# A change to a kernel

A Trainium2 kernel in raw Bass. Each change is traced through the code before it is run; then its result is given, and at the end why.

## The inputs

From the reference program:

~~~python
D_MODEL = 2048
BATCH = 1
SEQ = 512
DEPTH = 1
HEAD_DIM = 64
ATTN_HEADS = 16
ATTN_KV_HEADS = 4
ATTN_GROUP = ATTN_HEADS // ATTN_KV_HEADS
ATTN_WIDTH = ATTN_HEADS * HEAD_DIM
KV_WIDTH = ATTN_KV_HEADS * HEAD_DIM
WINDOW = 128
BLOCK = 128
RWKV_HEADS = 16
RWKV_HEAD_SIZE = 64
RWKV_WIDTH = RWKV_HEADS * RWKV_HEAD_SIZE
DECAY_RANK = 64
ICLR_RANK = 64
VRES_RANK = 32
GATE_RANK = 160
SHIFT_WIDTH = 3 * RWKV_WIDTH + DECAY_RANK + ICLR_RANK + GATE_RANK
FFN_HIDDEN = -(-8 * D_MODEL // (3 * 256)) * 256
IN_SPLITS = (ATTN_WIDTH, KV_WIDTH, KV_WIDTH, SHIFT_WIDTH, D_MODEL, D_MODEL)
N_IN = sum(IN_SPLITS)
NORM_EPS = 1e-5
LNX_EPS = 64e-5
kernel_name = 'hybrid_swa_sink_alibi_rwkv7_gated_swiglu'
_drawn_inputs = setup_inputs
def setup_inputs(seed: int = 0) -> dict:
    key = jax.random.key(seed)
    ks = jax.random.split(key, 32)
    L, D, C = DEPTH, D_MODEL, RWKV_WIDTH
    def nrm(k, shape, scale):
        return jax.random.normal(k, shape, jnp.float32) * scale
    def uni(k, shape, lo, hi):
        return jax.random.uniform(k, shape, jnp.float32, lo, hi)
    return {
        'x': nrm(ks[0], (BATCH, SEQ, D), 1.0),
        'norm_mix': 1.0 + nrm(ks[1], (L, D), 0.02),
        'norm_ffn': 1.0 + nrm(ks[2], (L, D), 0.02),
        'norm_final': 1.0 + nrm(ks[3], (D,), 0.02),
        'w_in': nrm(ks[4], (L, D, N_IN), D ** -0.5),
        'attn_sinks': nrm(ks[5], (L, ATTN_HEADS), 0.5),
        'tshift_mix': uni(ks[6], (L, SHIFT_WIDTH), 0.0, 1.0),
        'decay_up': nrm(ks[7], (L, DECAY_RANK, C), 0.1 * DECAY_RANK ** -0.5),
        'decay_bias': uni(ks[8], (L, C), -5.0, 1.0),
        'iclr_up': nrm(ks[9], (L, ICLR_RANK, C), 0.1 * ICLR_RANK ** -0.5),
        'iclr_bias': nrm(ks[10], (L, C), 0.1),
        'gate_up': nrm(ks[11], (L, GATE_RANK, C), GATE_RANK ** -0.5),
        'k_k': 0.85 + nrm(ks[12], (L, C), 0.05),
        'k_a': 1.0 + nrm(ks[13], (L, C), 0.05),
        'r_k': nrm(ks[14], (L, RWKV_HEADS, RWKV_HEAD_SIZE), 0.1),
        'lnx_w': 1.0 + nrm(ks[15], (L, C), 0.02),
        'lnx_b': nrm(ks[16], (L, C), 0.02),
        'vres_down': nrm(ks[17], (L - 1, D, VRES_RANK), D ** -0.5),
        'vres_mix': uni(ks[18], (L - 1, VRES_RANK), 0.0, 1.0),
        'vres_up': nrm(ks[19], (L - 1, VRES_RANK, C), VRES_RANK ** -0.5),
        'vres_bias': 1.0 + nrm(ks[20], (L - 1, C), 0.1),
        'w_branch_attn': nrm(ks[21], (L, ATTN_WIDTH, D), ATTN_WIDTH ** -0.5),
        'w_branch_rwkv': nrm(ks[22], (L, C, D), C ** -0.5),
        'w_out': nrm(ks[23], (L, D, D), D ** -0.5),
        'ffn_gate': nrm(ks[24], (L, D, FFN_HIDDEN), D ** -0.5),
        'ffn_up': nrm(ks[25], (L, D, FFN_HIDDEN), D ** -0.5),
        'ffn_down': nrm(ks[26], (L, FFN_HIDDEN, D), FFN_HIDDEN ** -0.5),
    }
def setup_inputs(seed=0):
    import zlib
    import numpy as np
    out = dict(_drawn_inputs(seed))
    spreads = {}
    factors = {'norm_mix': 4.288,
     'norm_ffn': 13.488,
     'norm_final': 25.405,
     'attn_sinks': 154.244,
     'decay_up': 22.786,
     'iclr_up': 4.41,
     'iclr_bias': 4.307,
     'k_k': 45.403,
     'k_a': 3.442,
     'lnx_w': 64.0,
     'lnx_b': 64.0}
    for name, (base, spread) in spreads.items():
        noise = np.random.default_rng([zlib.crc32(name.encode()), seed]).standard_normal(out[name].shape)
        drawn = base * np.exp(spread * noise) if base else spread * noise
        out[name] = __import__('jax').numpy.asarray(drawn.astype(out[name].dtype))
    for name, factor in factors.items():
        out[name] = (out[name] * factor).astype(out[name].dtype)
    return out
~~~

## The kernel

This version passes the check below. Parts that the changes do not touch are left out, as marked.

~~~python
import math
from contextlib import ExitStack
import numpy as np
import concourse.bass as bass
from concourse import mybir
P = 128
D_MODEL, T_SEQ = 2048, 512
KD = D_MODEL // P
HEADS, HD = 16, 64
KV_HEADS = 4
GROUP = HEADS // KV_HEADS
WIDTH = HEADS * HD
KV_WIDTH = KV_HEADS * HD
PAIRS = WIDTH // P
# ... lines 15 to 21 stand in the diff
DECAY_RANK, ICLR_RANK, GATE_RANK = 64, 64, 160
FFN_HIDDEN = -(-8 * D_MODEL // (3 * 256)) * 256
GROUPS_F = 4
FG = FFN_HIDDEN // P // GROUPS_F
NORM_EPS, LNX_EPS = 1e-5, 64e-5
# ... lines 27 to 41 left out
NCST = 10
UNITS = 2 * NB
ATT_FILL = ({"first": 0, "scores": 6, "probs": 4, "out": 2},
            {"first": 8, "scores": 2, "probs": 1, "out": 2})
FILL_TILE0 = (ATT_TILES, LOW0, RW0)
# ... lines 47 to 56 stand in the diff
    off += FFN0
    return g * FGRP + i * 2 + off, off % 2, g * (FGRP // 2) + i + off // 2
class Arena:
    def __init__(self, nc, at):
        self.nc, self.at = nc, at
    def __call__(self, name, shape, dt=mybir.dt.float32):
        size = int(np.prod(shape)) * (1 if dt == mybir.dt.uint8 else 4)
        t = self.nc.alloc_sbuf_tensor_at(name, [P] + list(shape), dt, offset=self.at)
        self.at += -(-size // 32) * 32
        return t
def build_layer(nc, xT, w_slots, w_ups, w_gu, w_down, norms, pair_cst, low_mu,
                sinks, consts, scan_lq, level_masks, att_cst, out):
    f32, f32r, u8 = mybir.dt.float32, mybir.dt.float32r, mybir.dt.uint8
    ALU, ACT = mybir.AluOpType, mybir.ActivationFunctionType
    AX = mybir.AxisListType.X
    MUL, ADD, SUB = ALU.mult, ALU.add, ALU.subtract
    V, A, PE = nc.vector, nc.scalar, nc.tensor
# ... lines 74 to 83 left out
    ident, ones, head_ones, head_mean, head_center = (cst[:, i, :] for i in range(5))
    norm_g = keep("norm_g", [3, KD])
    front = Arena(nc, keep.at)
# ... lines 87 to 92 left out
    start = Arena(nc, front.at)
# ... lines 94 to 96 left out
    qkv = Arena(nc, front.at)
# ... lines 98 to 100 left out
    vtok = [qkv(f"vtok{g}", [NB, P]) for g in range(STAGES)]
    assert qkv.at <= start.at
    att = Arena(nc, start.at)
# ... lines 104 to 110 left out
    rowmax, negmax, rowsum, sinkexp, rowinv = (
        [att(f"{n}{i}", [GROUP]) for i in range(2)]
        for n in ("rowmax", "negmax", "rowsum", "sinkexp", "rowinv"))
    rw = Arena(nc, front.at)
    scanlq = rw("scanlq", [T_SEQ + 3 * P])
# ... lines 116 to 123 stand in the diff
        rw(n, [T_SEQ]) for n in ("kkbuf", "kap", "tmp2", "gbuf", "bonus"))
    scratch_end = rw.at
    zq = rw("zq", [NB, 2, P])
    lq = rw("lq", [2, NB, 3, P])
    Lt = rw("Lt", [2, NB, P])
    Ln = rw("Ln", [2, NB, CHUNK])
# ... lines 130 to 136 stand in the diff
    gout = [rw(f"gout{i}", [T_SEQ]) for i in range(2)]
    back = Arena(nc, keep.at)
    M_hi, M_lo = back("M_hi", [KD, T_SEQ], f32r), back("M_lo", [KD, T_SEQ], f32r)
    late = Arena(nc, back.at)
    rstd = late("rstd", [T_SEQ])
# ... lines 142 to 149 left out
    ffn = Arena(nc, keep.at)
# ... lines 151 to 153 left out
    merged_end = keep.at + 2 * KD * T_SEQ * 4
# ... lines 155 to 157 left out
    assert ffn.at <= merged_end
    assert max(rw.at, att.at, early.at, late.at, fend.at) <= nc.sbuf_usable_end
    with ExitStack() as ctx:
        def sem(name):
            return ctx.enter_context(nc.semaphore(name))
        dense = [ctx.enter_context(nc.psum_tensor(f"dense{i}", [P, T_SEQ], f32)) for i in range(2)]
        R = [ctx.enter_context(nc.psum_tensor(f"work{i}", [P, T_SEQ], f32)) for i in range(6)]
        RX, RW, RP = (R[3], R[2]), R[4], (R[5], R[0])
        RL = (R[2], R[0])
# ... lines 167 to 190 left out
            sem("tok_done"), sem("tok_read"), sem("g_done"), sem("g_read"))
        xb_read = sem("xb_read")
        l_read = sem("l_read")
        ln_done, ln_read, lv_done, lv_read = (
            sem("ln_done"), sem("ln_read"), sem("lv_done"), sem("lv_read"))
# ... lines 196 to 201 stand in the diff
        y_done, y_ready = sem("y_done"), sem("y_ready")
        cen_done, cen_read = sem("cen_done"), sem("cen_read")
        var_done, var_read, var_root = sem("var_done"), sem("var_read"), sem("var_root")
        y_fin, y_stored = sem("y_fin"), sem("y_stored")
        gate_ready, gate_stored = sem("gate_ready"), [sem(f"gate_stored{s}") for s in range(2)]
# ... lines 207 to 223 left out
        heads = [slice(e * HD, e * HD + HD) for e in range(2)]
        assert HD == CHUNK
# ... lines 226 to 229 left out
        def by_block(ap):
            return ap.rearrange("p (t n) -> p t n", t=NB)
        def of_head(bank, e):
# ... lines 233 to 254 left out
        def _(sp):
# ... lines 256 to 295 left out
            sp.wait_ge(y_done, PAIRS)
            for h in range(PAIRS):
                end = min(2 * h + 2, KD - 1)
# ... lines 299 to 356 left out
        def _(pool):
            def low_part(ix, cols=SLOT):
                n, s, _ = ix
                pool.wait_ge(hi_ready, n + 1)
                nc.gpsimd.tensor_tensor(wlo[s][:, 0:cols], raw[s][:, 0:cols],
                                        whi[s][:, 0:cols].bitcast(f32), SUB).then_inc(lo_ready, 1)
# ... lines 363 to 392 left out
        def _(act):
            act.sem_inc(evacuated, 2)
            act.sem_inc(pt_read, 1)
            act.sem_inc(pv_read, 2)
            act.sem_inc(cen_read, 1)
            act.sem_inc(y_stored, 16)
            for s in range(2):
                act.sem_inc(gate_stored[s], 16)
                act.sem_inc(x2_stored[s], 16)
            def copy(dst, src, scale=1.0):
                return A.activation(dst, src, ACT.Copy, scale=scale)
            def split(ix, cols=SLOT):
# ... lines 405 to 408 left out
                copy(whi[s][:, 0:cols], raw[s][:, 0:cols]).then_inc(hi_ready, 1)
            act.wait_ge(norms_loaded, 16)
            def hi_part(k):
                act.wait_ge(x_loaded[k // 2], 16)
                copy(H_hi[:, k, :], X[:, k, :], norm_g[:, 0, k:k + 1]).then_inc(h_hi_ready, 1)
            def square(k):
                if k >= 4:
                    act.wait_ge(sq_used[k % 2], k // 2 - 1)
                A.activation(sq[k % 4][:], X[:, k, :], ACT.Square).then_inc(sq_ready, 1)
# ... lines 418 to 427 left out
            copy(kT[0][:], dense[0][:]).then_inc(evacuated, 1)
            split(index(0, 2, 2))
            act.wait_ge(tile_done, 2)
            copy(vT[0][:], dense[1][:]).then_inc(evacuated, 1)
            act.wait_ge(ms_ready, 1)
            A.activation(rstd1[:], rstd1[:], ACT.Sqrt).then_inc(rms_ready, 1)
            for n in range(1, ATT_TILES):
                split(index(0, 2, n + 2))
            for g in range(STAGES):
# ... lines 437 to 440 left out
                def exps(w):
# ... lines 442 to 447 left out
                    A.activation(sinkexp[w % 2][:], sinkexp[w % 2][:], ACT.Exp).then_inc(exp_done, 1)
                act.wait_ge(vt_done, g + 1)
                copy(vtok[g][:], by_block(R[0][:])).then_inc(vtok_ready, 1)
                exps(0)
                fill("first")
                for w in range(UNITS):
# ... lines 454 to 460 left out
                    copy(pT[:, 1, :], R[0][:]).then_inc(pt_read, 1)
# ... lines 462 to 474 left out
            A.activation(low[1][:], low[1][:], ACT.Sigmoid)
            A.activation(low[2][:], low[2][:], ACT.Sigmoid).then_inc(low_ready, 1)
            act.wait_ge(rw_loaded, 48)
            with act.Fori(0, PAIRS // 2) as i:
                for u in range(2):
# ... lines 480 to 483 left out
                    def gate_step(tile, k):
# ... lines 485 to 489 left out
                        A.activation(gout[tile % 2][:], gout[tile % 2][:], ACT.Sigmoid
# ... lines 491 to 498 left out
                    A.activation(grow[:], R[0][:], ACT.Sigmoid, bias=c[:, C_DB:C_DB + 1]
                                 ).then_inc(up_read, 1)
                    A.activation(icl[:], R[1][:], ACT.Sigmoid, bias=c[:, C_IB:C_IB + 1]
                                 ).then_inc(up_read, 1)
                    copy(gbuf[:], R[2][:]).then_inc(up_read, 1)
                    act.wait_ge(cum_ready, p + 1)
# ... lines 505 to 510 stand in the diff
                    front_tile(2)
                    fill("prep")
                    for bank, dst, count in ((R[1], btok, 1), (R[2], ktok, 2), (R[0], vtk, 3)):
                        act.wait_ge(tok_done, p * 3 + count)
                        copy(dst[:], by_block(bank[:])).then_inc(tok_read, 1)
                    fill("tok")
                    for w in range(2 * NB):
                        act.wait_ge(g_read, p * (2 * NB) + w + 1)
                        copy(Lt[:, w % 2, w // 2, :], g_bank(w)[:, 0:P]).then_inc(l_read, 1)
                    fill("solve")
# ... lines 521 to 528 stand in the diff
                        act.wait_ge(w1_done, p * LEVELS + level + 1)
                        copy(W1[:], R_half(RW)).then_inc(w1_read, 1)
                        act.wait_ge(x_done, p * LEVELS + level + 1)
                        for e in range(2):
                            done = copy(Xc[heads[e], :, heads[0]], of_head(RX[0], e))
# ... lines 534 to 548 stand in the diff
                    fill("u")
                    fill("state")
                    act.wait_ge(y_done, p + 1)
                    copy(csum[:], R[5][:]).then_inc(y_ready, 1)
                    fill("y")
                    act.wait_ge(cen_done, p + 1)
                    copy(kkbuf[:], R[0][:])
                    A.activation(tmp1[:], R[0][:], ACT.Square).then_inc(cen_read, 1)
                    fill("center")
                    act.wait_ge(var_read, p + 2)
                    A.activation(tmp2[:], tmp2[:], ACT.Sqrt).then_inc(var_root, 1)
            act.wait_ge(tile_done, MERGE0)
            for k in range(KD - 1):
                act.wait_ge(ystage_loaded[k // 2], 16)
                copy(H_hi[:, k, :], ystage[:, k, :]).then_inc(yb_hi, 1)
            act.wait_ge(y_fin, PAIRS)
            copy(H_hi[:, KD - 1, :], bonus[:]).then_inc(yb_hi, 1)
            with act.Fori(0, KD // 2) as i:
                for u in range(2):
# ... lines 568 to 570 left out
                    copy(tile_of(M_hi, m), mrg[u][:]).then_inc(m_hi_ready, 1)
            with act.Fori(0, KD // 2) as i:
                for u in range(2):
# ... lines 574 to 578 left out
                    A.activation(sqx[:], x2[u][:], ACT.Square).then_inc(x2sq_ready, 1)
                    copy(tile_of(H_hi, m), x2[u][:], norm_g[:, 1, bass.ds(m, 1)]).then_inc(x2_hi, 1)
            act.wait_ge(ms2_ready, 1)
            A.activation(rstd[:], rstd[:], ACT.Sqrt).then_inc(rms2_ready, 1)
            def hidden(g, t, cols):
                for u in range(2):
                    if u == 1:
                        hn = g * FG + t
                        act.wait_ge(gate_n_ready, hn + 1)
                        A.activation(gate_s[:], gate_n[:], ACT.Silu).then_inc(silu_ready, 1)
                    split(ffn_index(g, t, u + 2), cols)
                    if u == 1:
                        act.wait_ge(hid_ready, hn + 1)
                        copy(tile_of(G_hi, t), hid[:]).then_inc(g_hi_ready, 1)
            def last_square(m):
                act.wait_ge(fin_ready, m + 1)
                act.wait_ge(acc_ready, m + KD + 1)
                A.activation(fsq[:], tile_of(resid, m), ACT.Square).then_inc(fsq_ready, 1)
# ... lines 597 to 615 left out
            A.activation(rstd[:], rstd[:], ACT.Sqrt).then_inc(rms2_ready, 1)
        @block.vector
        def _(dve):
            dve.sem_inc(var_read, 1)
            dve.sem_inc(bank_read, 2)
            dve.sem_inc(acc_ready, 1)
            def fence():
                V.drain()
# ... lines 624 to 626 left out
            for k in range(KD):
                dve.wait_ge(h_hi_ready, k + 1)
                V.scalar_tensor_tensor(H_lo[:, k, :], X[:, k, :], norm_g[:, 0, k:k + 1],
                                       H_hi[:, k, :].bitcast(f32), MUL, SUB).then_inc(h_lo_ready, 1)
# ... lines 631 to 640 left out
            V.tensor_scalar(rstd1[:], R[0][:], 1.0 / D_MODEL, NORM_EPS, MUL, ADD).then_inc(ms_ready, 1)
# ... lines 642 to 647 left out
            def evacuate(dst, n, s):
                dve.wait_ge(tile_done, n + 1)
                V.tensor_tensor(dst, rstd1[:], dense[s][:], MUL).then_inc(evacuated, 1)
            def evacuate_qkv(g, j):
# ... lines 652 to 656 left out
                else:
                    dve.wait_ge(tile_done, n + 1)
                    V.scalar_tensor_tensor(qT[g][:, j - 2, :], dense[n % 2][:], HD ** -0.5, rstd1[:],
                                           MUL, MUL).then_inc(evacuated, 1)
            def shift(dst, mu, scratch=tmp1):
# ... lines 662 to 665 left out
                V.scalar_tensor_tensor(dst, scratch[:], mu, cur, MUL, ADD).then_inc(shifted, 1)
# ... lines 667 to 669 left out
            for g in range(STAGES):
# ... lines 671 to 679 left out
                def stats(w):
# ... lines 681 to 687 left out
                    for h in range(GROUP):
                        V.scalar_tensor_tensor(
# ... lines 690 to 692 left out
                            MUL, ADD)
                    fence()
                    V.tensor_reduce(rowmax[s][:], probs[s][:, :, k0:2 * BLOCK], AX, ALU.max)
                    fence()
                    sinks_e = sink[:, head0:head0 + GROUP]
                    V.tensor_tensor(rowmax[s][:], rowmax[s][:], sinks_e, ALU.max)
                    fence()
                    V.tensor_scalar(negmax[s][:], rowmax[s][:], -1.0, None, MUL)
                    V.tensor_tensor(sinkexp[s][:], sinks_e, rowmax[s][:], SUB).then_inc(stats_ready, 1)
                def normalise(w):
                    s = w % 2
                    dve.wait_ge(exp_done, g * UNITS + w + 1)
                    V.tensor_tensor(rowsum[s][:], rowsum[s][:], sinkexp[s][:], ADD)
                    fence()
                    V.reciprocal(rowinv[s][:], rowsum[s][:])
                    fence()
                    k0 = first_key(w % NB)
                    for h in range(GROUP):
                        p_h = probs[s][:, h, k0:2 * BLOCK]
                        last = V.tensor_scalar(p_h, p_h,
                                               rowinv[s][:, h:h + 1], None, MUL)
                    last.then_inc(probs_ready, 1)
                stats(0)
                fill("first")
                for w in range(UNITS):
                    normalise(w)
                    if w + 1 < UNITS:
                        stats(w + 1)
                    for place in ("scores", "probs", "out"):
# ... lines 722 to 729 stand in the diff
                    p = i * 2 + u
                    n0 = i * (2 * RW_TILES) + RW0 + u * RW_TILES
                    c = cp[u]
                    col = lambda k: c[:, k:k + 1]
                    s0 = (RW0 + u * RW_TILES) % 2
# ... lines 735 to 740 left out
                    zn, q = zq[:, :, 0, :], zq[:, :, 1, :]
# ... lines 742 to 745 left out
                    fence()
                    V.tensor_scalar(kkbuf[:], kbuf[:], col(C_KK), None, MUL)
                    fence()
                    V.tensor_tensor(tmp1[:], kkbuf[:], kkbuf[:], MUL).then_inc(ksq_ready, 1)
# ... lines 750 to 755 stand in the diff
                    V.scalar_tensor_tensor(kbuf[:], tmp2[:], 1.0, kbuf[:], ADD, MUL)
                    fence()
                    dve.wait_ge(exps_ready, p + 1)
                    V.tensor_tensor(kap[:], kbuf[:], grow[:], MUL)
                    evacuate(proj[:, 1:T_SEQ + 1], n0 + 1, 1 - s0)
                    shift(rbuf[:], col(C_MUR), csum)
                    dve.wait_ge(kn_done, p + 1)
                    V.tensor_scalar(tmp1[:], R[3][:], 1e-24, None, ALU.max).then_inc(kn_read, 1)
                    fence()
                    V.tensor_tensor(q, by_block(rbuf[:]), by_block(a_in[:]), MUL)
                    V.scalar_tensor_tensor(tmp2[:], rbuf[:], col(C_RK), kbuf[:], MUL, MUL)
                    dve.wait_ge(kn_root, p + 1)
                    V.reciprocal(tmp1[:], tmp1[:])
                    fence()
                    V.scalar_tensor_tensor(kkbuf[:], kkbuf[:], -1.0, tmp1[:], MUL, MUL)
                    fence()
                    V.tensor_tensor(zn, zn, by_block(kkbuf[:]), MUL)
                    V.scalar_tensor_tensor(tmp1[:], icl[:], -1.0, kkbuf[:], MUL, MUL)
                    fence()
                    V.tensor_tensor(icl[:], tmp1[:], grow[:], MUL).then_inc(prep_ready, 1)
                    evacuate(proj[:, 1:T_SEQ + 1], n0 + 2, s0)
                    shift(vbuf[:], col(C_MUV))
                    V.tensor_copy(Y[:].rearrange("p e t n -> p (e t) n"), wide(ident, 2 * NB))
                    fence()
                    dve.wait_ge(bonus_done, p + 1)
                    dve.wait_ge(y_stored, p * 16 + 16)
                    V.tensor_tensor(bonus[:], vbuf[:], R[3][:], MUL).then_inc(bonus_read, 1)
                    fill("prep")
                    fill("tok")
                    for t in range(NB):
# ... lines 786 to 793 stand in the diff
                    for level in range(LEVELS):
                        dve.wait_ge(x_done, p * LEVELS + level + 1)
                        for e in range(2):
                            done = V.tensor_copy(Xc[heads[e], :, heads[1]], of_head(RX[1], e))
                        done.then_inc(xb_read, 1)
                        fill("level_a")
                        for e in range(2):
                            dve.wait_ge(p2_done, p * (2 * LEVELS) + 2 * level + e + 1)
                            dve.sem_inc(p2_seen, 1)
                            mask = masks[:, P + level * HALF:P + (level + 1) * HALF]
                            V.copy_predicated(
                                second_halves(Y[:, e], level),
                                wide(mask, NB).rearrange("p t (g n) -> p t g n", n=2 << level),
                                R_half(RP[e]).rearrange("p t (g n) -> p t g n", n=2 << level)
# ... lines 808 to 831 stand in the diff
                        fill(place)
                    dve.wait_ge(var_done, p + 1)
                    V.tensor_scalar(tmp2[:], R[1][:], LNX_EPS, None, ADD).then_inc(var_read, 1)
                    dve.wait_ge(var_root, p + 1)
                    V.reciprocal(tmp1[:], tmp2[:])
                    fence()
                    V.tensor_tensor(kkbuf[:], kkbuf[:], tmp1[:], MUL)
                    fence()
                    V.tensor_scalar(kkbuf[:], kkbuf[:], col(C_LW), col(C_LB), MUL, ADD)
                    fence()
                    V.tensor_tensor(kkbuf[:], kkbuf[:], bonus[:], ADD)
                    fence()
                    V.tensor_tensor(bonus[:], kkbuf[:], gbuf[:], MUL).then_inc(y_fin, 1)
            for k in range(PAIRS, KD):
                dve.wait_ge(yb_hi, k + 1)
                V.tensor_tensor(H_lo[:, k, :], ystage[:, k, :] if k < KD - 1 else bonus[:],
                                H_hi[:, k, :].bitcast(f32), SUB).then_inc(rwkv_lo, 1)
            with dve.Fori(0, KD // 2) as i:
                for u in range(2):
# ... lines 851 to 854 left out
                    V.tensor_tensor(mtmp[:], gin[u][:, 0, :], a_bank[:], MUL)
                    dve.wait_ge(tile_done, m + MERGE0 + 1)
                    V.tensor_tensor(mrg[u][:], gin[u][:, 1, :], b_bank[:], MUL).then_inc(merge_read, 1)
                    fence()
                    V.tensor_tensor(mrg[u][:], mrg[u][:], mtmp[:], ADD).then_inc(mrg_ready, 1)
                    dve.wait_ge(m_hi_ready, m + 1)
                    V.tensor_tensor(tile_of(M_lo, m), mrg[u][:], tile_of(M_hi, m).bitcast(f32), SUB
                                    ).then_inc(m_lo_ready, 1)
            V.memset(sqacc[:], 0.0)
            with dve.Fori(0, KD // 2) as i:
                for u in range(2):
                    m = i * 2 + u
                    bank = dense[(OUT0 + u) % 2]
# ... lines 868 to 870 left out
                    V.tensor_tensor(x2[u][:], xin[u][:], bank[:], ADD).then_inc(bank_read, 1)
                    V.drain().then_inc(x2_ready, 1)
                    dve.wait_ge(x2sq_ready, m + 1)
                    V.tensor_tensor(sqacc[:], sqacc[:], sqx[:], ADD).then_inc(acc_ready, 1)
# ... lines 875 to 879 left out
            V.tensor_scalar(rstd[:], R[2][:], 1.0 / D_MODEL, NORM_EPS, MUL, ADD).then_inc(ms2_ready, 1)
# ... lines 881 to 883 left out
            def hidden_tiles(g):
                with dve.Fori(0, FG) as t:
# ... lines 886 to 888 left out
                    V.tensor_tensor(gate_n[:], rstd[:], dense[s][:], MUL).then_inc(bank_read, 1)
                    V.drain().then_inc(gate_n_ready, 1)
                    dve.wait_ge(tile_done, n + 2)
                    V.tensor_tensor(hid[:], rstd[:], dense[1 - s][:], MUL).then_inc(bank_read, 1)
                    fence()
                    dve.wait_ge(silu_ready, hn + 1)
                    V.tensor_tensor(hid[:], hid[:], gate_s[:], MUL).then_inc(hid_ready, 1)
# ... lines 896 to 913 left out
            def last_down(i, u, add=True):
                down_tile(GROUPS_F - 1, i, u)
                V.drain().then_inc(fin_ready, 1)
                if add:
                    dve.wait_ge(fsq_ready, i * 2 + u + 1)
                    V.tensor_tensor(facc[:], facc[:], fsq[:], ADD).then_inc(acc_ready, 1)
# ... lines 920 to 925 left out
            V.tensor_scalar(rstd[:], R[2][:], 1.0 / D_MODEL, NORM_EPS, MUL, ADD).then_inc(ms2_ready, 1)
# ... lines 927 to 929 left out
            for m in range(KD):
                V.scalar_tensor_tensor(resid[:, m, :], resid[:, m, :], norm_g[:, 2, m:m + 1], rstd[:],
                                       MUL, MUL).then_inc(out_ready, 1)
        @block.tensor
        def _(pe):
            pe.sem_inc(pt_done, 2)
            pe.sem_inc(pv_done, 1)
            pe.sem_inc(ups_done, 2)
# ... lines 938 to 970 left out
            for g in range(STAGES):
# ... lines 972 to 998 left out
                for w in range(UNITS):
# ... lines 1000 to 1009 left out
                    for half in seen:
                        bank = (R[5], R[0])[half]
# ... lines 1012 to 1024 left out
            with pe.Fori(0, PAIRS // 2) as i:
                for u in range(2):
# ... lines 1027 to 1053 left out
                    PE.matmul(R[3][:], head_ones, tmp1[:], start=True, stop=True).then_inc(kn_done, 1)
# ... lines 1055 to 1057 left out
                    PE.matmul(R[3][:], head_ones, tmp2[:], start=True, stop=True).then_inc(bonus_done, 1)
# ... lines 1059 to 1068 left out
                    for t in range(NB):
                        for e in range(2):
                            w = 2 * t + e
                            bank = g_bank(w)
                            if w >= 4:
                                pe.wait_ge(l_read, p * (2 * NB) + w - 3)
                            tok = slice(t * P, (t + 1) * P)
# ... lines 1076 to 1080 left out
                    pe.wait_ge(g_read, (p + 1) * (2 * NB))
                    pe.wait_ge(l_read, (p + 1) * (2 * NB))
# ... lines 1083 to 1092 left out
                    pe.wait_ge(ln_read, (p + 1) * 2)
                    for level in range(LEVELS):
                        for e in range(2):
                            if level:
                                pe.wait_ge(p2_read, p * (2 * LEVELS) + 2 * level - 1 + e)
                            for t in range(NB):
                                done = PE.matmul(RW[heads[e], t * HALF:(t + 1) * HALF], Ln[:, e, t, :],
                                                 second_halves(Y[:, e, t, :], level),
# ... lines 1101 to 1103 left out
                            for t in range(NB):
                                at = (e * NB + t) * CHUNK
                                for c in range(2):
                                    rows = heads[c]
                                    done = PE.transpose(RX[c][0:CHUNK, at:at + CHUNK],
                                                        Y[rows, e, t, rows], ident[rows, rows])
                        done.then_inc(x_done, 1)
                        fill("level_a")
# ... lines 1112 to 1114 left out
                        for e in range(2):
                            for t in range(NB):
                                if level < LEVELS - 1 or e + t == 0:
                                    done = PE.matmul(RP[e][:, t * HALF:(t + 1) * HALF],
                                                     Xc[heads[e], t, :], W1[heads[e], t, :],
                                                     start=True, stop=True)
                                    continue
                                for lo in (0, CHUNK):
                                    mid, c0 = lo + CHUNK // 2, t * HALF + lo // 2
                                    done = PE.matmul(RP[e][lo:mid, c0:c0 + CHUNK // 2],
                                                     Xc[heads[e], t, lo:mid],
                                                     W1[heads[e], t, lo // 2:mid - lo // 2],
                                                     start=True, stop=True)
# ... lines 1128 to 1163 stand in the diff
                    PE.matmul(R[0][:], head_center, csum[:], start=True, stop=True).then_inc(cen_done, 1)
                    fill("center")
                    pe.wait_ge(cen_read, p + 2)
                    PE.matmul(R[1][:], head_mean, tmp1[:], start=True, stop=True).then_inc(var_done, 1)
            pe.wait_ge(evacuated, MERGE0 + 2)
# ... lines 1169 to 1194 left out
            def later_tile(ix, ks=KD, hi=H_hi, lo=H_lo):
# ... lines 1196 to 1198 left out
                steps(s, dense[s], range(ks), 0, ks - 1, hi, lo).then_inc(tile_done, 1)
            def tile_as_ready(ix, ready, count, depth=KD, hi=H_hi, lo=H_lo):
# ... lines 1201 to 1206 left out
                steps(s, dense[s], [depth - 1], 0, depth - 1, hi, lo).then_inc(tile_done, 1)
# ... lines 1208 to 1219 left out
            PE.matmul(R[2][:], ones, sqacc[:], start=True, stop=True).then_inc(ss2_done, 1)
# ... lines 1221 to 1233 left out
            PE.matmul(R[2][:], ones, fsq[:], start=False, stop=True).then_inc(ss2_done, 1)
# ... lines 1235 to 1237 left out
def _shape_constants():
# ... lines 1239 to 1244 left out
    lq_mask = np.stack([same & (t >= s), same & (t > s), same & (t >= s)], 1).astype(np.float32)
# ... lines 1246 to 1261 left out
def kernel(**inputs):
# ... lines 1263 to 1266 left out
    at = np.cumsum([0, WIDTH, KV_WIDTH, KV_WIDTH, WIDTH, WIDTH, WIDTH, DECAY_RANK, ICLR_RANK,
# ... lines 1268 to 1317 left out
~~~

## The check

Each version is built for the chip and then run in the instruction-level simulator with its race detector on. The run must end, and the outputs must be finite and agree with the reference within bounds. A version can fail by a data race, a semaphore race, a deadlock, NaN or inf, wrong values, a read of memory that it has not written, or a refusal by the build. The simulator fills memory that was never written with NaN and refuses most reads of bytes that still belong to an earlier tile. The race detector takes semaphore waits and drains, with what follows from them, as order. Queue order serves between TensorE's matmuls and transposes, except in the row-tile case below; on another engine it does not order a compute instruction's write after an earlier compute instruction's read, whatever the distance. It also counts as data races, when nothing orders them, two engines on one PSUM bank and 32-partition quadrant, reads included; two matmuls from different row tiles of one tiling mode into one bank and quadrant; and two Pool instructions in which different Q7 cores both read or both write the same 16 partitions, the cores being counted from each operand's start partition. A wait on an engine's compute instruction covers its earlier compute instructions. Most reads of SBUF or PSUM bytes last written under another tensor's name are refused, padding included.

## Change 1, to the kernel above

~~~diff
--- before.py
+++ after.py
@@ -15,7 +15,6 @@
 BLOCK = 128
 NB = T_SEQ // BLOCK
 CHUNK = 64
-CHUNKS = T_SEQ // CHUNK
 LEVELS = 5
 HALF = P // 2
 LAMBDA = math.exp(-0.5)
@@ -47,10 +46,11 @@
 for _g in range(STAGES):
     assert (UNITS * (sum(ATT_FILL[_g].values()) - ATT_FILL[_g]["first"]) + ATT_FILL[_g]["first"]
             == (FILL_TILE0[_g + 1] - FILL_TILE0[_g]) * KD)
-FILL = {"prep": 2, "tok": 2, "solve": 2, "level_a": 2, "level_b": 1, "rhs": 2, "u": 2, "state": 1,
-        "y": 1, "center": 2}
+FILL = {"prep": 4, "tok": 3, "solve": 2, "level_a": 2, "level_b": 1, "join_a": 2, "join_b": 2,
+        "rhs": 3, "u": 3, "state": 2, "y": 2, "center": 2}
 assert (FILL["prep"] + FILL["tok"] + FILL["solve"] + LEVELS * (FILL["level_a"] + FILL["level_b"])
-        + CHUNKS * (FILL["rhs"] + FILL["u"] + FILL["state"]) + FILL["y"] + FILL["center"]) == 4 * KD
+        + FILL["join_a"] + FILL["join_b"] + NB * (FILL["rhs"] + FILL["u"] + FILL["state"])
+        + FILL["y"] + FILL["center"]) == 4 * KD
 def index(i, per, off):
     return i * per + off, off % 2, i * (per // 2) + off // 2
 def ffn_index(g, i, off):
@@ -116,8 +116,10 @@
     scan_mask = scanlq[:, 0:T_SEQ]
     lq_mask = scanlq[:, T_SEQ:T_SEQ + 3 * P]
     masks = rw("masks", [P + LEVELS * HALF], u8)
+    lq_keep = rw("lq_keep", [3 * P], u8)
     cp_all = rw("cp_all", [PAIRS, NCST])
     cp = [rw(f"cp{i}", [NCST]) for i in range(2)]
+    middle, carry = rw("middle", [NB]), rw("carry", [NB])
     kbuf, rbuf, vbuf = (rw(n, [T_SEQ]) for n in ("kbuf", "rbuf", "vbuf"))
     grow, csum, a_in, icl = (rw(n, [T_SEQ]) for n in ("grow", "csum", "a_in", "icl"))
     kkbuf, kap, tmp2, gbuf, bonus = (
@@ -130,7 +132,10 @@
     Y = rw("Y", [2, NB, P])
     masks_f32 = Y[:].rearrange("p e t n -> p (e t n)")[:, 0:P + LEVELS * HALF]
     Xc = Lt[:, 0]
+    join_x = Lt[0:CHUNK, 0].rearrange("p t n -> p (t n)")
+    join_w = Lt[0:CHUNK, 1].rearrange("p t n -> p (t n)")
     W1 = rw("W1", [NB, HALF])
+    Lcross = rw("Lcross", [2, NB, CHUNK])
     btok, ktok, vtk = (rw(n, [NB, P]) for n in ("btok", "ktok", "vtk"))
     lv, rhs, utok = (rw(n, [NB, P]) for n in ("lv", "rhs", "utok"))
     S, SA = rw("S", [P]), rw("SA", [P])
@@ -196,6 +201,9 @@
         x_done, x_read, w1_done, w1_read = (
             sem("x_done"), sem("x_read"), sem("w1_done"), sem("w1_read"))
         p2_done, p2_seen, p2_read = sem("p2_done"), sem("p2_seen"), sem("p2_read")
+        join_w_done, join_x_done, join_done = sem("join_w_done"), sem("join_x_done"), sem("join_done")
+        join_w_read, join_x_read, join_read = sem("join_w_read"), sem("join_x_read"), sem("join_read")
+        g_seen, join_seen = sem("g_seen"), sem("join_seen")
         m1_done, rhs_ready, m2_done, u_ready = (
             sem("m1_done"), sem("rhs_ready"), sem("m2_done"), sem("u_ready"))
         m3_done, s_ready, sa_ready = sem("m3_done"), sem("s_ready"), sem("sa_ready")
@@ -505,6 +513,7 @@
                     A.activation(a_in[:], csum[:], ACT.Exp, scale=-LAMBDA)
                     A.activation(zq[:, :, 0, :], zq[:, :, 0, :], ACT.Exp, scale=-LAMBDA)
                     A.activation(grow[:], csum[:], ACT.Exp, scale=LAMBDA).then_inc(exps_ready, 1)
+                    A.activation(carry[:, 0:NB - 1], carry[:, 0:NB - 1], ACT.Exp, scale=-LAMBDA)
                     front_tile(1)
                     act.wait_ge(kn_read, p + 1)
                     A.activation(tmp1[:], tmp1[:], ACT.Sqrt).then_inc(kn_root, 1)
@@ -521,8 +530,9 @@
                     for e in range(2):
                         act.wait_ge(ln_done, p * 2 + e + 1)
                         for c in heads:
-                            done = copy(Ln[c, e], by_block(RL[e][c, :])[:, :, c])
-                        done.then_inc(ln_read, 1)
+                            copy(Ln[c, e], by_block(RL[e][c, :])[:, :, c])
+                        copy(Lcross[heads[1], e], by_block(RL[e][heads[1], :])[:, :, heads[0]]
+                             ).then_inc(ln_read, 1)
                     act.wait_ge(lv_done, p + 1)
                     copy(lv[:], by_block(R[1][:])).then_inc(lv_read, 1)
                     for level in range(LEVELS):
@@ -534,15 +544,19 @@
                         done.then_inc(x_read, 1)
                         fill("level_a")
                         fill("level_b")
-                    for n in range(CHUNKS):
-                        t, lo = n // 2, CHUNK * (n % 2)
-                        if n + 1 < CHUNKS:
-                            end = n * CHUNK + CHUNK - 1
-                            act.wait_ge(s_ready, p * CHUNKS + n + 1)
-                            copy(SA[:], S[:], a_in[:, end:end + 1]).then_inc(sa_ready, 1)
-                        act.wait_ge(m2_done, p * CHUNKS + n + 1)
-                        copy(utok[lo:lo + CHUNK, t, :], R[3][lo:lo + CHUNK, 0:P]).then_inc(u_ready, 1)
-                        if n:
+                    act.wait_ge(join_w_done, p + 1)
+                    copy(join_w, R[4][0:CHUNK, :]).then_inc(join_w_read, 1)
+                    act.wait_ge(join_x_done, p + 1)
+                    copy(join_x, R[3][0:CHUNK, :]).then_inc(join_x_read, 1)
+                    fill("join_a")
+                    fill("join_b")
+                    for t in range(NB):
+                        if t + 1 < NB:
+                            act.wait_ge(s_ready, p * NB + t + 1)
+                            copy(SA[:], S[:], carry[:, t:t + 1]).then_inc(sa_ready, 1)
+                        act.wait_ge(m2_done, p * NB + t + 1)
+                        copy(utok[:, t, :], R[3][:, 0:P]).then_inc(u_ready, 1)
+                        if t:
                             fill("u")
                             fill("state")
                         fill("rhs")
@@ -722,8 +736,11 @@
                         fill(place)
             dve.wait_ge(rw_loaded, 48)
             V.tensor_copy(masks[:], masks_f32)
-            V.memset(rhs[:], 0.0)
-            V.memset(utok[:], 0.0)
+            V.memset(by_block(scan_mask)[:, :, CHUNK:CHUNK + 1], 1.0)
+            V.memset(lq_mask[0:CHUNK, :].rearrange("p (a n) -> p a n", a=3)[:, :, CHUNK:P], 1.0)
+            V.memset(lq[:], 0.0)
+            fence()
+            V.tensor_copy(lq_keep[:], lq_mask)
             fence()
             with dve.Fori(0, PAIRS // 2) as i:
                 for u in range(2):
@@ -750,6 +767,15 @@
                     dve.wait_ge(up_read, p * 3 + 3)
                     V.tensor_tensor_scan(csum[:], scan_mask, grow[:], 0.0, MUL, ADD)
                     fence()
+                    at_middle = by_block(csum[:])[:, :, CHUNK - 1:CHUNK]
+                    V.tensor_copy(middle[:].unsqueeze(2), at_middle)
+                    fence()
+                    V.tensor_tensor(by_block(csum[:]), by_block(csum[:]),
+                                    middle[:].unsqueeze(2).to_broadcast([P, NB, P]), SUB)
+                    fence()
+                    V.tensor_tensor(carry[:, 0:NB - 1].unsqueeze(2),
+                                    by_block(csum[:])[:, 0:NB - 1, P - 1:P],
+                                    middle[:, 1:NB].unsqueeze(2), ADD)
                     V.tensor_tensor(zn, by_block(csum[:]), by_block(grow[:]), SUB).then_inc(cum_ready, 1)
                     V.tensor_scalar(tmp2[:], icl[:], 1.0, col(C_KA), SUB, MUL)
                     fence()
@@ -786,8 +812,9 @@
                         for e in range(2):
                             bank = g_bank(2 * t + e)
                             dve.wait_ge(g_done, p * (2 * NB) + 2 * t + e + 1)
-                            V.tensor_tensor(lq[:, e, t].rearrange("p a b -> p (a b)"),
-                                            bank[:, P:4 * P], lq_mask, MUL)
+                            dve.sem_inc(g_seen, 1)
+                            V.copy_predicated(lq[:, e, t].rearrange("p a b -> p (a b)"), lq_keep[:],
+                                              bank[:, P:4 * P])
                             V.copy_predicated(Y[:, e, t, :], masks[:, 0:P], bank[:, 0:P]
                                               ).then_inc(g_read, 1)
                     fill("solve")
@@ -808,24 +835,28 @@
                             ).then_inc(p2_read, 1)
                         fill("level_b")
                     V.memset(S[:], 0.0).then_inc(s_ready, 1)
-                    for n in range(CHUNKS):
-                        t, lo = n // 2, CHUNK * (n % 2)
-                        dve.wait_ge(m1_done, p * CHUNKS + n + 1)
-                        if n == 0:
+                    fill("join_a")
+                    dve.wait_ge(join_done, p + 1)
+                    V.tensor_copy(Y[heads[0]].rearrange("p e t n -> p (e t) n")[:, :, heads[1]],
+                                  R[5][heads[0], :].rearrange("p (g n) -> p g n", n=CHUNK)
+                                  ).then_inc(join_read, 1)
+                    fill("join_b")
+                    for t in range(NB):
+                        dve.wait_ge(m1_done, p * NB + t + 1)
+                        if t == 0:
                             dve.wait_ge(lv_read, p + 1)
-                        V.tensor_tensor(rhs[lo:lo + CHUNK, t, :], lv[lo:lo + CHUNK, t, :],
-                                        R[2][lo:lo + CHUNK, 0:P], ADD).then_inc(rhs_ready, 1)
-                        if n:
+                        V.tensor_tensor(rhs[:, t, :], lv[:, t, :], R[2][:, 0:P], ADD
+                                        ).then_inc(rhs_ready, 1)
+                        if t:
                             fill("u")
                             fill("state")
                         fill("rhs")
-                        if n + 1 < CHUNKS:
-                            end = n * CHUNK + CHUNK - 1
-                            dve.wait_ge(m3_done, p * (CHUNKS - 1) + n + 1)
-                            dve.wait_ge(sa_ready, p * (CHUNKS - 1) + n + 1)
+                        if t + 1 < NB:
+                            dve.wait_ge(m3_done, p * (NB - 1) + t + 1)
+                            dve.wait_ge(sa_ready, p * (NB - 1) + t + 1)
                             for e in range(2):
                                 d = slice(e * HD, e * HD + HD)
-                                last = V.scalar_tensor_tensor(S[d, d], R[4][d, d], a_in[d, end:end + 1],
+                                last = V.scalar_tensor_tensor(S[d, d], R[4][d, d], carry[d, t:t + 1],
                                                               SA[d, d], MUL, ADD)
                             last.then_inc(s_ready, 1)
                     for place in ("u", "state", "y", "center"):
@@ -1128,36 +1159,60 @@
                             done.then_inc(p2_done, 1)
                         fill("level_b")
                     pe.wait_ge(p2_read, (p + 1) * (2 * LEVELS))
-                    for n in range(CHUNKS):
-                        t, lo = n // 2, CHUNK * (n % 2)
-                        here = slice(lo, lo + CHUNK)
-                        pe.wait_ge(s_ready, p * CHUNKS + n + 1)
-                        PE.matmul(R[2][here, 0:P], zq[:, t, 0, here], S[:], start=True, stop=True
+                    pe.sem_inc(join_seen, 1)
+                    first, second = heads
+                    for e in range(2):
+                        for t in range(NB):
+                            at = slice((e * NB + t) * CHUNK, (e * NB + t + 1) * CHUNK)
+                            done = PE.matmul(R[4][first, at], Lcross[second, e, t, :],
+                                             Y[second, e, t, second], start=True, stop=True)
+                    done.then_inc(join_w_done, 1)
+                    for e in range(2):
+                        for t in range(NB):
+                            at = slice((e * NB + t) * CHUNK, (e * NB + t + 1) * CHUNK)
+                            done = PE.transpose(R[3][first, at], Y[first, e, t, first],
+                                                ident[first, first])
+                    done.then_inc(join_x_done, 1)
+                    fill("join_a")
+                    pe.wait_ge(join_w_read, p + 1)
+                    pe.wait_ge(join_x_read, p + 1)
+                    pe.sem_inc(join_seen, 1)
+                    for g in range(2 * NB):
+                        at = slice(g * CHUNK, (g + 1) * CHUNK)
+                        done = PE.matmul(R[5][first, at], join_x[:, at], join_w[:, at],
+                                         start=True, stop=True)
+                    done.then_inc(join_done, 1)
+                    fill("join_b")
+                    pe.wait_ge(join_read, p + 1)
+                    for t in range(NB):
+                        pe.wait_ge(s_ready, p * NB + t + 1)
+                        PE.matmul(R[2][:, 0:P], zq[:, t, 0, :], S[:], start=True, stop=True
                                   ).then_inc(m1_done, 1)
-                        PE.matmul(R[5][:, t * P + lo:t * P + lo + CHUNK], S[:], zq[:, t, 1, here],
-                                  start=(n % 2 == 0), stop=False, skip_group_check=True)
+                        PE.matmul(R[5][:, t * P:(t + 1) * P], S[:], zq[:, t, 1, :],
+                                  start=True, stop=False, skip_group_check=True)
                         fill("rhs")
-                        pe.wait_ge(rhs_ready, p * CHUNKS + n + 1)
+                        pe.wait_ge(rhs_ready, p * NB + t + 1)
                         for e in range(2):
-                            done = PE.matmul(R[3][here, heads[e]], Y[:, e, t, here],
-                                             rhs[:, t, heads[e]], start=True, stop=True)
+                            done = PE.matmul(R[3][:, heads[e]], Y[:, e, t, :], rhs[:, t, heads[e]],
+                                             start=True, stop=True)
                         done.then_inc(m2_done, 1)
                         fill("u")
-                        pe.wait_ge(u_ready, p * CHUNKS + n + 1)
-                        if n + 1 < CHUNKS:
-                            PE.matmul(R[4][:, 0:P], btok[here, t, :], utok[here, t, :],
+                        pe.wait_ge(u_ready, p * NB + t + 1)
+                        if t + 1 < NB:
+                            PE.matmul(R[4][:, 0:P], btok[:, t, :], utok[:, t, :],
                                       start=True, stop=False)
-                            PE.matmul(R[4][:, 0:P], ktok[here, t, :], vtk[here, t, :],
+                            PE.matmul(R[4][:, 0:P], ktok[:, t, :], vtk[:, t, :],
                                       start=False, stop=True).then_inc(m3_done, 1)
-                        if n % 2:
-                            for e in range(2):
-                                dst = R[5][heads[e], t * P:(t + 1) * P]
-                                PE.matmul(dst, utok[:, t, heads[e]], lq[:, e, t, 0, :],
-                                          start=False, stop=False, skip_group_check=True)
-                                done = PE.matmul(dst, vtk[:, t, heads[e]], lq[:, e, t, 2, :],
-                                                 start=False, stop=True, skip_group_check=True)
-                            if n + 1 == CHUNKS:
-                                done.then_inc(y_done, 1)
+                        for e in range(2):
+                            PE.matmul(R[5][heads[e], t * P:(t + 1) * P], utok[:, t, heads[e]],
+                                      lq[:, e, t, 0, :], start=False, stop=False,
+                                      skip_group_check=True)
+                        for e in range(2):
+                            done = PE.matmul(R[5][heads[e], t * P:(t + 1) * P], vtk[:, t, heads[e]],
+                                             lq[:, e, t, 2, :], start=False, stop=True,
+                                             skip_group_check=True)
+                        if t + 1 == NB:
+                            done.then_inc(y_done, 1)
                         fill("state")
                     fill("y")
                     pe.wait_ge(y_ready, p + 1)
~~~

### Trace

1. Inventory in diff order.
- `CHUNKS` goes; `FILL` gains `join_a` and `join_b`, and the tail loop runs NB = 4 trips.
- New SBUF: `lq_keep` (384 B), `middle` and `carry` (32 B slots each), `Lcross` (2048 B). Aliases `join_x` and `join_w` lie on `Lt`.
- Eight new semaphores.
- ACT: exp of `carry`, copy into `Lcross`, two join copies, tail over t.
- DVE: masks edited, `lq` zeroed, `csum` recentred, `lq` written by predicated copy, join copy into `Y`, tail over t.
- PE: join matmuls in R[4], R[3], R[5]; tail uses K = 128 in R[2], R[5], R[3], R[4].

2. Does the fill total hold? 4+3+2 = 9; levels 5*(2+1) = 15 gives 24; joins give 28; 4*(3+3+2) = 32 gives 60; y and center give 64 = 4*KD. PE runs rhs, u, state per trip. ACT and DVE run rhs(0), then u(0), state(0), rhs(1), and so on, with u, state, y after the loop. The sequence is the same on all three.

3. Could the lag of ACT's fills deadlock? A tile edge at step 32 falls in u(0) and one at 48 in u(2). ACT runs its u(0) fill only after `m2_done` for t=1, so PE must go from step 31 to 39 without it. The splits are indexed two tiles ahead and there are two dense banks, so PE needs ACT's work of the previous edge at 16, inside level 2. For step 48, PE needs ACT's u(0) fill, which follows m2(1), long before. The bodies of `fill` are left out; the printed structure leaves no cycle.

4. Is the recentred decay right? The memset of `scan_mask` column 64 of each block to 1.0 makes the scan run over 128 tokens. `middle` is copied after a fence, subtracted after another fence, and `carry` reads `csum` after a third. At t=0, carry = end relative to middle(0) + middle(1). State in middle reference becomes exp(-LAMBDA*carry)*(S+R[4]), which is what `SA` and the scalar_tensor_tensor form. Only columns 0..2 are written, and only t=0..2 are read.

5. Who orders `carry`? DVE writes it before `zn` increments `cum_ready`, and ACT waits for that. ACT's exp comes after the increment of `exps_ready`, which looks late. DVE later waits `kn_root`, incremented by a later ACT instruction, so it covers the exp. ACT's own scale read follows `s_ready`, incremented by a DVE instruction after that `kn_root` wait; the same-engine hazard is covered too. Next pair's write comes after `sa_ready` has been waited for.

6. Can exponents overflow? Recentring bounds each factor by exp(0.6065*64), about 7e16, so a masked product is about 5e33 times the operands even in the extreme. The biases lie in -5..1, so real sums are well lower. Masked entries are no longer multiplied: `copy_predicated` drops them over zeros from `V.memset(lq[:], 0.0)`. Values needed for s<t have net decay below one.

7. Mask orientation: `lq` is rhs with `utok` as lhsT, so the partition is source s and the column is t. Setting partitions 0..63, columns 64..127 to 1 in all three planes is exactly s in the first half, t in the second. `lq_keep` is copied after the fence, and another fence precedes the loop. All SBUF operands start at partition 0. The memset of `lq` follows `rw_loaded` >= 48; whether SP's loads wait for all attention readers of those bytes is left out.

8. Join algebra. `Y` holds the transposed inverse, so the missing block is Y11 @ L21^T @ Y22. R[4] = `Lcross[second]`^T @ Y22, with Lcross having rows t in second and columns s in first: L21^T Y22. R[3] gets Y11^T; using it as lhsT gives Y11 @ W. The sign follows the levels, which compute Y @ (L^T Y) the same way. R[5] group g = e*NB+t matches `(e t)` in the copy, shapes [64, 8, 64] on both sides.

9. Was the cross quadrant of RL written? `by_block(RL[e][c, :])[:, :, c]` picks diagonals out of 128-wide blocks, which fits full transposes. The writing lines are left out. `Lcross` has [64,4,64] on both sides, and its increment covers the two preceding Ln copies: two per pair, against `(p + 1) * 2`.

10. Join hazards. `p2_read` frees R[5]; the last level's p2 needed both `W1` and `Xc`, so R[4] and R[3] have been read. R[4] rows 0..63 are written only from row tile 64 in the join, R[3] and R[5] only from row tile 0; waits through ACT or DVE separate earlier users. `join_x` overwrites `Xc` after `join_x_done`, a later PE instruction than p2, and `xb_read` was behind p2. `join_w` overwrites Lt half 1, last read by transposes before `ln_done`. PE waits for both reads before R[5] and for `join_read` before m1. The `*_seen` semaphores have no waiter.

11. Tail counts, pair p. `s_ready`: memset plus three = 4 = NB. `m3_done` and `sa_ready`: three each, against p*3+t+1. `m1_done`, `rhs_ready`, `m2_done`, `u_ready`: four each. t=0: R[2] is read by DVE before `rhs_ready`; S is updated after m3, covering PE's reads of S; `s_ready` lets m1(1) overwrite R[2]. t=3 skips m3 and the update. Pair 1 starts at 4 and 3.

12. PSUM bits. The Trainium skill's page "PSUM — Partial Sum Buffer" says a start clears the whole bank's bits on the quadrants that the matmul writes, but not its data. In R[5], block t finishes its `lq` matmuls before block t+1 starts, so no open sum loses its bits. R[3]'s second head start leaves the first's finished data. R[4] starts and stops within one trip.

13. Unwritten bytes: the memsets of `rhs` and `utok` are gone. Now `rhs[:, t, :]` and `utok[:, t, :]` are written over all 128 partitions before m2 and m3 of t read them; no other t is read. `lv` is copied whole.

14. Space grows by about 2.5 KiB; the total cannot be formed from the printed lines. The new bytes are dead by the last `y_done`.

15. Weighing: nothing printed fails. The riskiest new access is `Lcross` reading RL's off-diagonal quadrant, supported by the 128-wide block indexing; next is ACT's `carry` exp behind `exps_ready`, closed by `dve.wait_ge(kn_root, p + 1)`. Residual doubt lies in hidden fill code, the `lq` memset order and the space sum. The forecast is a pass.

Verdict before the run: it passes the check (chance of passing: 80 in 100).

### Result

The version passed the check. It also gave the right result on a Trainium2 chip.

## Why change 1 passed

A near version read memory that it had not written, or went out of bounds:

~~~text
RuntimeError: Attempt to read data for sbuf tensor carry_107 (id: 64) accessed memory that's potentially conflicting with
  - qT0_75 (line 64, 
~~~

From that version to this one:

~~~diff
--- before.py
+++ after.py
@@ -204,4 +204,5 @@
         join_w_done, join_x_done, join_done = sem("join_w_done"), sem("join_x_done"), sem("join_done")
         join_w_read, join_x_read, join_read = sem("join_w_read"), sem("join_x_read"), sem("join_read")
+        g_seen, join_seen = sem("g_seen"), sem("join_seen")
         m1_done, rhs_ready, m2_done, u_ready = (
             sem("m1_done"), sem("rhs_ready"), sem("m2_done"), sem("u_ready"))
@@ -513,5 +514,5 @@
                     A.activation(zq[:, :, 0, :], zq[:, :, 0, :], ACT.Exp, scale=-LAMBDA)
                     A.activation(grow[:], csum[:], ACT.Exp, scale=LAMBDA).then_inc(exps_ready, 1)
-                    A.activation(carry[:], carry[:], ACT.Exp, scale=-LAMBDA)
+                    A.activation(carry[:, 0:NB - 1], carry[:, 0:NB - 1], ACT.Exp, scale=-LAMBDA)
                     front_tile(1)
                     act.wait_ge(kn_read, p + 1)
@@ -812,4 +813,5 @@
                             bank = g_bank(2 * t + e)
                             dve.wait_ge(g_done, p * (2 * NB) + 2 * t + e + 1)
+                            dve.sem_inc(g_seen, 1)
                             V.copy_predicated(lq[:, e, t].rearrange("p a b -> p (a b)"), lq_keep[:],
                                               bank[:, P:4 * P])
@@ -1158,4 +1160,5 @@
                         fill("level_b")
                     pe.wait_ge(p2_read, (p + 1) * (2 * LEVELS))
+                    pe.sem_inc(join_seen, 1)
                     first, second = heads
                     for e in range(2):
@@ -1174,4 +1177,5 @@
                     pe.wait_ge(join_w_read, p + 1)
                     pe.wait_ge(join_x_read, p + 1)
+                    pe.sem_inc(join_seen, 1)
                     for g in range(2 * NB):
                         at = slice(g * CHUNK, (g + 1) * CHUNK)
~~~

The easiest place to break is the fourth column of `carry`. It is allocated as `rw("carry", [NB])`, four columns, but DVE writes only `carry[:, 0:NB - 1]`, since only three block boundaries exist. Column 3 has no writer. The bytes lie in the `rw` arena, over the attention phase's memory, so they last held another tensor's data.

The exp keeps inside the written part: `A.activation(carry[:, 0:NB - 1], carry[:, 0:NB - 1], ACT.Exp, scale=-LAMBDA)`. The later readers, `carry[:, t:t + 1]` and `carry[d, t:t + 1]`, stand under `if t + 1 < NB`, so t is 0, 1 or 2.

The near version had `carry[:]` on both sides of that exp and read column 3. The message names `carry_107` as the tensor read and `qT0_75` as the conflicting one, which matches stale bytes of an attention buffer. The deciding rule comes from the check and the message: most reads of bytes last written under another tensor's name are refused. No printed reader uses column 3 after the exp, so the stale value would likely have stayed out of the outputs; that is not run on a chip.

The passing version ran right in the simulator and, separately, on a Trainium2 chip.

The trace in hindsight. The forecast was right. Step 4 decided it: "Only columns 0..2 are written, and only t=0..2 are read" holds for the state update. It never quoted the exp's slice, however, and step 5 treated that exp for order only, so the one access that broke the near version was closed by implication. Step 15 ranked the `Lcross` read and the order of the exp as riskiest, not its extent.



Steps 3, 7, 9 and 14 rested on left-out lines: the `fill` bodies, the release of attention bytes, the transposes that write `RL`, and the space total. Step 8 took the sign and orientation from the level structure. The pass settles these doubts for the simulator, and the separate chip run showed a right result.

To carry over. When a change allocates one column per block but fills only the boundaries between blocks, compare the slice of every whole-buffer operation on it with the slice written, especially in memory reused from an earlier phase.
